# A change to a kernel

A Trainium2 kernel in raw Bass. Each change is traced through the code before it is run; then its result is given, and at the end why.

## The inputs

From the reference program:

~~~python
D_MODEL = 1024
BATCH = 1
SEQ = 256
DEPTH = 2
POOL_WINDOWS = (2, 4, 8, 16)
N_POOL_GROUPS = 4
POOL_GROUP_DIM = 64
POOL_WIDTH = N_POOL_GROUPS * POOL_GROUP_DIM
DIFF_HEADS = 6
DIFF_HEAD_DIM = 64
DIFF_V_DIM = 2 * DIFF_HEAD_DIM
DIFF_QK = 2 * DIFF_HEADS * DIFF_HEAD_DIM
DIFF_WIDTH = DIFF_HEADS * DIFF_V_DIM
DIFF_QBLOCK = 128
CONV_CH = 256
CONV_WIDTH = 31
MOBA_HEADS = 6
MOBA_HEAD_DIM = 128
MOBA_WIDTH = MOBA_HEADS * MOBA_HEAD_DIM
MOBA_BLOCK = 256
MOBA_TOPK = 3
MOBA_QCHUNK = 16
MIX_WIDTH = POOL_WIDTH + DIFF_WIDTH
AB_IN = POOL_WIDTH + 2 * DIFF_QK + DIFF_WIDTH
CD_IN = 2 * CONV_CH + 3 * MOBA_WIDTH
D_FF = -(-8 * D_MODEL // (3 * 256)) * 256
N_AB = (DEPTH + 1) // 2
N_CD = DEPTH // 2
EPS = 1e-6
NEG = -1e30
kernel_name = "hybrid_pool_diffattn_conformer_moba_trunk"
_drawn_inputs = setup_inputs
def setup_inputs(seed: int = 0) -> dict:
    key = jax.random.key(seed)
    ks = jax.random.split(key, 20)
    f32 = jnp.float32
    def nrm(k, shape, s):
        return jax.random.normal(k, shape, f32) * s
    return {
        "x": nrm(ks[0], (BATCH, SEQ, D_MODEL), 1.0),
        "norm_mix_g": 1.0 + nrm(ks[1], (DEPTH, D_MODEL), 0.02),
        "norm_ffn_g": 1.0 + nrm(ks[2], (DEPTH, D_MODEL), 0.02),
        "norm_final_g": 1.0 + nrm(ks[3], (D_MODEL,), 0.02),
        "ab_w_in": nrm(ks[4], (N_AB, D_MODEL, AB_IN), D_MODEL ** -0.5),
        "ab_w_out": nrm(ks[5], (N_AB, MIX_WIDTH, D_MODEL), MIX_WIDTH ** -0.5),
        "pool_w": nrm(ks[6], (N_AB, N_POOL_GROUPS, POOL_GROUP_DIM, POOL_GROUP_DIM), POOL_GROUP_DIM ** -0.5),
        "pool_scale": 1.0 + nrm(ks[7], (N_AB, POOL_WIDTH), 0.02),
        "diff_lambda": nrm(ks[8], (N_AB, 4, DIFF_HEAD_DIM), 0.1),
        "diff_subln_g": 1.0 + nrm(ks[9], (N_AB, DIFF_V_DIM), 0.02),
        "cd_w_in": nrm(ks[10], (N_CD, D_MODEL, CD_IN), D_MODEL ** -0.5),
        "cd_w_out": nrm(ks[11], (N_CD, MIX_WIDTH, D_MODEL), MIX_WIDTH ** -0.5),
        "conv_w": nrm(ks[12], (N_CD, CONV_WIDTH, CONV_CH), CONV_WIDTH ** -0.5),
        "conv_b": nrm(ks[13], (N_CD, CONV_CH), 0.02),
        "conv_ln_g": 1.0 + nrm(ks[14], (N_CD, CONV_CH), 0.02),
        "conv_ln_b": nrm(ks[15], (N_CD, CONV_CH), 0.02),
        "ffn_w_gate": nrm(ks[16], (DEPTH, D_MODEL, D_FF), D_MODEL ** -0.5),
        "ffn_w_up": nrm(ks[17], (DEPTH, D_MODEL, D_FF), D_MODEL ** -0.5),
        "ffn_w_down": nrm(ks[18], (DEPTH, D_FF, D_MODEL), D_FF ** -0.5),
    }
def setup_inputs(seed=0):
    import zlib
    import numpy as np
    out = dict(_drawn_inputs(seed))
    spreads = {}
    factors = {'norm_ffn_g': 3.253,
     'norm_final_g': 3.013,
     'pool_scale': 7.182,
     'diff_subln_g': 3.933,
     'conv_b': 5.781,
     'conv_ln_g': 8.0,
     'conv_ln_b': 8.0}
    for name, (base, spread) in spreads.items():
        noise = np.random.default_rng([zlib.crc32(name.encode()), seed]).standard_normal(out[name].shape)
        drawn = base * np.exp(spread * noise) if base else spread * noise
        out[name] = __import__('jax').numpy.asarray(drawn.astype(out[name].dtype))
    for name, factor in factors.items():
        out[name] = (out[name] * factor).astype(out[name].dtype)
    return out
~~~

## The kernel

This version passes the check below. Parts that the changes do not touch are left out, as marked.

~~~python
import math
from contextlib import ExitStack
import concourse.bass as bass
from concourse import mybir
F32 = mybir.dt.float32
F32R = mybir.dt.float32r
BF16 = mybir.dt.bfloat16
ALU = mybir.AluOpType
ACT = mybir.ActivationFunctionType
AX_X = mybir.AxisListType.X
P = 128
HALVES = 2
# ... lines 13 to 20 left out
SLAB = 2048
PARTED = 4
FIRST_SLABS = 2
FIRST_PARTS = 3
RAW_SLOTS = 3
SLOTS = 6
LOADS = 2
# ... lines 28 to 36 left out
def trunk(nc, x, x_cols, norm_mix_g, norm_ffn_g, norm_final_g, params_in, slabs, out):
    SEQ, D = x.shape
    KC = D // P
# ... lines 40 to 55 left out
    def in_register(i):
        return not isinstance(i, int)
    def unit_no(i, half):
        return 2 * half + i if i < 2 else 2 * i + half
    def up_slab(l, i):
        return ffn0[l] + 2 * i if not in_register(i) and i < 2 else ffn0[l] + 3 * i - 1
    def down_slab(l, i):
        return ffn0[l] + 3 * i + (4 if in_register(i) or i < NCH - 1 else 2)
    ctx = ExitStack()
    with ctx:
        def sb(name, shape, dt=F32):
            return ctx.enter_context(nc.sbuf_tensor(name, shape, dt))
        def sem(name):
            return ctx.enter_context(nc.semaphore(name))
        raw = sb("raw", [P, RAW_SLOTS, SLAB])
        w_hi = sb("w_hi", [P, SLOTS, SLAB], F32R)
        w_lo = sb("w_lo", [P, SLOTS, SLAB], F32R)
        xT = sb("xT", [P, KC, 2, HALVES, P], F32R)
        yT_hi = sb("yT_hi", [P, HALVES, KC, P], F32R)
        yT_lo = sb("yT_lo", [P, HALVES, KC, P], F32R)
        h = sb("h", [P, HALVES, D])
        xn = sb("xn", [P, D])
        gain = sb("gain", [P, D])
        v = sb("v", [P, HALVES, WIDTH])
        qk_sb = sb("qk_sb", [P, 2, 2, SEQ])
        work = sb("work", [P, 12, P])
        probT = sb("probT", [P, 2, 3, P])
        o_sb = sb("o_sb", [P, HALVES, 2, P])
        branch = sb("branch", [P, 4, TAPS - 1 + SEQ])
        per_count = sb("per_count", [P, 2, SEQ])
        u_sb = sb("u_sb", [P, HALVES, POOL])
        params = sb("params", [P, params_in.shape[1]])
        chan_half = sb("chan_half", [P, 2, 2])
        ident = sb("ident", [P, P])
        ident_b = sb("ident_b", [P, P], BF16)
        mask_b = sb("mask_b", [P, 4, P], BF16)
        sumsq = sb("sumsq", [P, 5])
        rows = sb("rows", [P, 3, SEQ])
        rscale = sb("rscale", [P, HALVES])
        power = sb("power", [P, 4])
        meansq = sb("meansq", [P, 4])
        rstd = sb("rstd", [P, 4])
        rmax = sb("rmax", [P, 8])
        nmax = sb("nmax", [P, 8])
        sums = sb("sums", [P, 8])
        coef = sb("coef", [P, 8])
        rsum = sb("rsum", [P, 8])
        osq = sb("osq", [P, 4])
        lam_t = sb("lam_t", [P, 4])
        stats = sb("stats", [P, HALVES, 6])
        mv = sb("mv", [P, HALVES, 2])
        bank = ctx.enter_context(nc.psum_tensor("bank", [P, 8, 512], F32))
        pw_sb = params[:, 0:P].rearrange("p (g d) -> p g d", g=2)
        subg = params[:, P:2 * P]
        lam_in = params[:, 2 * P:4 * P].rearrange("p (a n) -> p a n", a=4)
        chan = params[:, 4 * P:].rearrange("p (c n) -> p c n", c=2)
        rb = rows[:, 2, :].rearrange("p (n t) -> p n t", n=HALVES)
        rT = rows[:, 0:2, :]
        first_cols = rows[:, 0:2, :].rearrange("p s t -> p (s t)")[:, 0:KC + SEQ]
        gcol = first_cols[:, 0:KC]
        x_rest = h[:, :, :].rearrange("p n d -> p (n d)").rearrange("p (k t) -> p k t", k=KC)
        x_in = [first_cols[:, KC:KC + SEQ]] + [x_rest[:, k, :] for k in range(1, KC)]
        cols_of = x_cols[:, KC:].rearrange("p (k t) -> p k t", k=KC)
        p0 = work[:, 0:4, :]
        p1 = work[:, 4:12, :].rearrange("p (m b) k -> p m (b k)", b=2)
        tmp_t = work[:, 0:4, :].rearrange("p (n b) k -> p n (b k)", b=2)
        tmp_a = work[:, 4:8, :].rearrange("p (n b) k -> p n (b k)", b=2)
        xT_hi, xT_lo = (xT[:, :, s, :, :].rearrange("p k n t -> p n k t") for s in range(2))
        act_sb = work[:, 0:4, :].rearrange("p (n b) k -> p n (b k)", b=2)
        gate_up = work[:, 4:12, :].rearrange("p (n m b) k -> p n m (b k)", n=2, m=2)
        actT_hi = yT_hi[:, :, 0:4, :]
        actT_lo = yT_lo[:, :, 0:4, :]
        UPAD = 16
        u_in = branch[:, 0:2, 0:UPAD + SEQ]
        u_even = branch[:, 2:4, 0:UPAD + SEQ]
        u_odd = xn[:, 0:2 * (UPAD + SEQ)].rearrange("p (b t) -> p b t", b=2)
        dT = u_sb
        qT, kT = qk_sb[:, 0, :, :], qk_sb[:, 1, :, :]
        gained = qk_sb[:, :, :, :].rearrange("p m s t -> p m (s t)")
        ln = xn[:, 0:HALFD].rearrange("p (n t) -> p n t", n=2)
        PAD = TAPS - 1
        conv_in = branch[:, 0:2, 0:PAD + SEQ]
        conv_acc = branch[:, 2:4, 0:SEQ]
        x_loaded = [sem(f"x_loaded{i}") for i in range(HALVES)]
        cols_loaded = [sem(f"cols_loaded{i}") for i in range(4)]
        col0_hi = sem("col0_hi")
        cols_hi = sem("cols_hi")
        cols_lo = sem("cols_lo")
        rows_made = sem("rows_made")
        rows_t = sem("rows_t")
        rows_copied = sem("rows_copied")
        gain_loaded = sem("gain_loaded")
# ... lines 148 to 153 stand in the diff
        slab_used = sem("slab_used")
        part_hi = sem("part_hi")
        part_lo = sem("part_lo")
        consts = sem("consts")
        acc_done = sem("acc_done")
        edge_done = sem("edge_done")
        h_added = sem("h_added")
        squared = sem("squared")
        pow_asked = sem("pow_asked")
        pow_done = sem("pow_done")
        normed = sem("normed")
        gain_used = sem("gain_used")
        last_scaled = sem("last_scaled")
        normed_t = sem("normed_t")
        xt_hi = sem("xt_hi")
        xt_lo = sem("xt_lo")
        nat_done = sem("nat_done")
        nat_copied = sem("nat_copied")
        q_done = sem("q_done")
        q_copied = sem("q_copied")
        k_copied = sem("k_copied")
        q_half = sem("q_half")
        k_done = sem("k_done")
        scored = sem("scored")
        map_scored = sem("map_scored")
        nmax_ready = sem("nmax_ready")
        exp_done = sem("exp_done")
        probs_ready = sem("probs_ready")
        prob_t = sem("prob_t")
        probT_a = sem("probT_a")
        probT_b = sem("probT_b")
        o_done = sem("o_done")
        o_squared = sem("o_squared")
        o_ready = sem("o_ready")
        y_t = sem("y_t")
        y_hi = sem("y_hi")
        y_lo = sem("y_lo")
        y_half_lo = sem("y_half_lo")
        lam_exp = sem("lam_exp")
        branch_t = sem("branch_t")
        branch_act = sem("branch_act")
        branch_dve = sem("branch_dve")
        branch_lo = sem("branch_lo")
        pooled = sem("pooled")
        conv_step = sem("conv_step")
        up_done = sem("up_done")
        tanh_done = sem("tanh_done")
        gated = sem("gated")
        act_ready = sem("act_ready")
        act_t = sem("act_t")
        summed = sem("summed")
        at_hi = sem("at_hi")
        at_lo = sem("at_lo")
        dve_chain = sem("dve_chain")
        POWS = ([("norm", 0, 0), ("norm", 0, 1)] + [("head", j, 0) for j in range(3)]
                + [("norm", st, hf) for st in (1, 2) for hf in range(2)]
                + [("ln", 0, 0)] + [("norm", st, hf) for st in (3, 4) for hf in range(2)])
        def pow_no(kind, a, b=0):
# ... lines 212 to 217 stand in the diff
        TURNED = [2 * j + half for j in EDGE for half in range(HALVES)]
        def up_no(l, i):
            return len(EDGE) * l + EDGE.index(i) + 1
        def turn_no(l, n):
            return len(TURNED) * l + TURNED.index(n) + 1
        def sum_no(l, n):
            return 2 * (NCH - len(EDGE)) * l + n - 3
        def part_no(s, p=0):
            return FIRST_PARTS * s + p + 1 if s < FIRST_SLABS else FIRST_SLABS * (FIRST_PARTS - 1) + s + 1
        block = ctx.enter_context(nc.Block())
        @block.sync
        def _(sp):
            def into_slot(s):
                if in_register(s) or s >= RAW_SLOTS:
                    sp.wait_ge(lo_ready, s - RAW_SLOTS + 1)
# ... lines 233 to 245 stand in the diff
                    sp.dma_start(raw[:, s, c0:c0 + 256], slabs[s, :, c0:c0 + 256]).then_inc(raw_loaded[s], 16)
                if s == 0:
                    sp.dma_start(x_rest[:, 4:KC, :], cols_of[:, 4:KC, :]).then_inc(cols_loaded[3], 16)
            def load_gain(st):
                g = [norm_ffn_g[0:1, :], norm_mix_g[1:2, :], norm_ffn_g[1:2, :], norm_final_g][st - 1]
                if st > 1:
                    sp.wait_ge(normed, norm_no(st))
                sp.dma_start(gain[:, :], g.broadcast_to([P, D])).then_inc(gain_loaded, 16)
            def load_mix_in(l):
                for s in range(mix0[l], out0[l]):
                    if s < FIRST_SLABS:
                        load_first(s)
                    else:
                        load(s)
                    if s == NAT[0] + 1:
                        load_x()
                        sp.dma_start(params[:, :], params_in).then_inc(params_loaded, 16)
            def load_ffn(l):
                f = ffn0[l]
                for s in range(f, f + 5):
                    load(s)
                with sp.Fori(2, NCH) as i:
                    for a in range(3):
                        load(up_slab(l, i) + a, up_slab(l, 2) + a)
                load(f + 3 * NCH - 1)
            def load_x():
                sp.wait_ge(cols_lo, KC)
                for half in range(HALVES):
                    sp.dma_start(h[:, half, :], x[half * P:(half + 1) * P, :]).then_inc(x_loaded[half], 16)
            for l in range(2):
                load_mix_in(l)
                load_gain(2 * l + 1)
                for s in range(out0[l], ffn0[l]):
                    load(s)
                load_ffn(l)
                load_gain(2 * l + 2)
            for b in range(2):
                c = slice(b * HALFD, (b + 1) * HALFD)
                sp.wait_ge((normed, last_scaled)[b], (norm_no(4) + 1, 1)[b])
                sp.dma_start(out[0:P, c], h[:, 0, c]).then_inc(out_stored, 16)
            sp.wait_ge(normed, norm_no(4) + 2)
            sp.dma_start(out[P:2 * P, 3 * D // 4:], h[:, 1, 3 * D // 4:]).then_inc(out_stored, 16)
            sp.wait_ge(normed, norm_no(4) + 3)
            sp.wait_ge(last_scaled, 2)
            sp.dma_start(out[P:2 * P, 0:3 * D // 4], h[:, 1, 0:3 * D // 4]).then_inc(out_stored, 16)
            sp.wait_ge(out_stored, 16 * 2 * HALVES)
        @block.gpsimd
        def _(pool):
            made = [0]
            def step(ins):
                made[0] += 1
                ins.then_inc(consts, 1)
                pool.wait_ge(consts, made[0])
            step(nc.gpsimd.memset(power[:, :], -0.5))
            step(nc.gpsimd.memset(ident[:, :], 0.0))
            step(nc.gpsimd.affine_select(out=ident[:, :], in_=ident[:, :], compare_op=ALU.not_equal, fill=1.0,
                                         base=0, pattern=[[-1, P]], channel_multiplier=1))
            assert made[0] == IDENT_MADE
            step(nc.gpsimd.tensor_copy(ident_b[:, :], ident[:, :]))
            step(nc.gpsimd.memset(mask_b[:, :, :], 0.0))
            step(nc.gpsimd.affine_select(out=mask_b[:, :, :], in_=mask_b[:, :, :], compare_op=ALU.is_ge, fill=NEG,
                                         base=0, pattern=[[0, 4], [-1, P]], channel_multiplier=1))
            pool.wait_ge(cols_lo, KC)
            step(nc.gpsimd.memset(u_in[:, :, 0:UPAD], 0.0))
            for g, w in enumerate(POOL_WINDOWS):
                r = slice(64 * (g % 2), 64 * (g % 2) + 64)
                step(nc.gpsimd.memset(per_count[r, g // 2, :], 1.0 / w))
                for t in range(w - 1):
                    step(nc.gpsimd.memset(per_count[r, g // 2, t:t + 1], 1.0 / (t + 1)))
            assert made[0] == CONSTS_MADE
            for n, (kind, a, b) in enumerate(POWS):
                pool.wait_ge(pow_asked, n + 1)
                if kind == "norm":
                    o, i, e = rstd[:, b:b + 1], meansq[:, b:b + 1], power[:, 0:1]
                elif kind == "head":
                    o, i, e = osq[:, :], osq[:, :], power[:, :]
                else:
                    o, i, e = rstd[:, 2:4], meansq[:, 2:4], power[:, 0:2]
                nc.gpsimd.tensor_tensor(o, i, e, ALU.pow).then_inc(pow_done, 1)
        @block.scalar
        def _(act):
# ... lines 327 to 346 stand in the diff
                for k in ks:
                    act.wait_ge(cols_loaded[min(k, 2 + k // 4)], 16)
                    A(xT_hi[:, :, k, :], x_in[k].rearrange("p (n t) -> p n t", n=HALVES), ACT.Copy,
                      scale=gcol[:, k:k + 1]).then_inc(cols_hi, 1)
            def split_his(*slabs):
                for s in slabs:
                    if s < SLABS:
                        split_hi(s)
            def norm_squares(st, half):
                for b in range(2):
                    if st == 0:
                        if b == 0:
                            act.wait_ge(x_loaded[half], 16)
                    else:
                        act.wait_ge(h_added, 4 * (st - 1) + 2 * half + b + 1)
                    if b == 1 or half == 1 or st > 0:
                        act.wait_ge(squared, 4 * st + 2 * half + b)
                    A(xn[:, b * HALFD:(b + 1) * HALFD], h[:, half, b * HALFD:(b + 1) * HALFD], ACT.Square,
                      accum_out=sumsq[:, 2 * half + b:2 * half + b + 1]).then_inc(squared, 1)
            def norm_hi(st, half, blocks=(0, 1)):
                for b in blocks:
                    act.wait_ge(normed_t, norm_no(st, half, b) + 1)
                    A(xT_hi[:, half, 4 * b:4 * b + 4, :], bank[:, 6 + b, :].rearrange("p (k t) -> p k t", k=4),
                      ACT.Copy).then_inc(xt_hi, 1)
            def q_evac(g, sub=0):
                l, j = divmod(g, 3)
                if g == 0:
                    act.wait_ge(*((q_done, 1) if sub == 0 else (slab_used, mix0[0] + NAT[0] + 2)))
                    A(qT[:, sub, :], bank[:, Q_FIRST[sub], 0:SEQ], ACT.Copy).then_inc((q_half, q_copied)[sub], 1)
                    return
                act.wait_ge(q_done, g + 1)
                last = A(qT.rearrange("p s t -> p (s t)"), bank[:, QK_BANKS[l][j][0], :], ACT.Copy)
                if l == 1:
                    if j == 0:
                        last.then_inc(q_half, 1)
                    act.wait_ge(slab_used, mix0[l] + NAT[l] + 2 * j + 2)
                    last = A(kT.rearrange("p s t -> p (s t)"), bank[:, 5, :], ACT.Copy)
                last.then_inc(q_copied, 1)
            def exps(l, j):
                g, maps = 3 * l + j, 4 if l == 0 else 2
                scale = [rscale[:, 0:1], rscale[:, 1:2]] if l == 0 else [float(HD) ** -0.5] * 2
                b0, *b1 = SCORE_BANKS[j]
                act.wait_ge(nmax_ready, 2 * g + 1)
                for m in range(maps):
                    last = A(p0[:, m, :], bank[:, b0, m * P:(m + 1) * P], ACT.Exp, bias=nmax[:, m:m + 1],
                             scale=scale[0], accum_out=sums[:, m:m + 1])
                last.then_inc(exp_done, 1)
                act.wait_ge(nmax_ready, 2 * g + 2)
                for m in range(maps):
                    sub, i = divmod(m, maps // 2)
                    c = sub * 256
                    last = A(p1[:, m, :], bank[:, b1[i], c:c + 256], ACT.Exp,
                             bias=nmax[:, 4 + m:5 + m], scale=scale[1], accum_out=sums[:, 4 + m:5 + m])
                last.then_inc(exp_done, 1)
            def probT_evac(l, j):
                g = 3 * l + j
                for hd in range(1 + l):
                    act.wait_ge(prob_t, 2 * g + hd + 1)
                    A(probT[:, hd, :, :].rearrange("p b q -> p (b q)"), bank[:, PROB_T_BANKS[j][hd], 0:3 * P],
                      ACT.Copy).then_inc(probT_a, 1)
            def o_squares(j):
                act.wait_ge(o_done, j + 1)
                for i in range(4):
                    last = A(o_sb[:, i // 2, i % 2, :], bank[:, OUT_BANK[j], i * P:(i + 1) * P], ACT.Square,
                             accum_out=osq[:, i:i + 1])
                last.then_inc(o_squared, 1)
            def y_hi_evac(l, j):
                act.wait_ge(y_t, 3 * l + j + 1)
                A(yT_hi[:, :, 2 + 2 * j:4 + 2 * j, :],
                  bank[:, Y_BANK[l][j], :].rearrange("p (h k t) -> p h k t", h=2, k=2), ACT.Copy).then_inc(y_hi, 1)
            def mix0_act():
                split_his(4, 5)
                for half in range(HALVES):
                    norm_squares(0, half)
                split_his(6)
                for half in range(HALVES):
                    act.wait_ge(pow_done, pow_no("norm", 0, half))
                    act.wait_ge(slab_used, 2)
                    A(v[:, half, 0:512], bank[:, 4 + half, :], ACT.Copy, scale=rstd[:, half:half + 1])\
                        .then_inc(nat_copied, 1)
                for half in range(HALVES):
                    act.wait_ge(slab_used, 4)
                    A(u_sb[:, half, :], bank[:, 6 + half, 0:POOL], ACT.Copy, scale=rstd[:, half:half + 1])
                    A(v[:, half, 512:768], bank[:, 6 + half, 256:512], ACT.Copy, scale=rstd[:, half:half + 1])\
# ... lines 431 to 488 left out
                act.wait_ge(branch_t, 3)
                A(conv_in[:, :, PAD:PAD + SEQ], bank[:, 6, :].rearrange("p (c t) -> p c t", c=2), ACT.Copy,
                  scale=0.5).then_inc(branch_act, 1)
                last_v_evac(0)
                split_his(m + 9)
                last_v_evac(1)
                split_his(m + 10)
                q_evac(3)
                split_his(o)
                exps(1, 0)
                split_his(o + 1)
                q_evac(4)
                probT_evac(1, 0)
                y_hi_evac(1, 0)
                exps(1, 1)
                split_his(o + 2, o + 3)
                q_evac(5)
                probT_evac(1, 1)
                y_hi_evac(1, 1)
                exps(1, 2)
                split_his(f)
                probT_evac(1, 2)
                split_his(f + 1)
                y_hi_evac(1, 2)
                act.wait_ge(branch_t, 5)
                for c in range(2):
                    A(conv_in[:, c, 0:SEQ], bank[:, 5, c * 256:(c + 1) * 256], ACT.Tanh,
                      bias=chan_half[:, c, 1:2], scale=chan_half[:, c, 0:1]).then_inc(branch_act, 1)
                act.wait_ge(branch_dve, CONV_SWISHED)
                A(yT_hi[:, :, 0:2, :].rearrange("p h c t -> p c h t"),
                  conv_acc.rearrange("p c (h t) -> p c h t", h=2), ACT.Copy, scale=0.5).then_inc(branch_act, 1)
                split_his(f + 2)
            def last_squares():
                for n, c in enumerate((slice(0, HALFD), slice(HALFD, HALFD + 256))):
                    act.wait_ge(h_added, 15 + n)
                    act.wait_ge(squared, 18 + n)
                    A(xn[:, c], h[:, 1, c], ACT.Square, scale=float(D) ** -0.5, accum_out=sumsq[:, 2 + n:3 + n])\
                        .then_inc(squared, 1)
            def last_scale(half):
                act.wait_ge(pow_done, pow_no("norm", 4, half))
                act.wait_ge(gain_used, 2 + half)
                c = slice(0, HALFD) if half else slice(HALFD, 2 * HALFD)
                A(h[:, half, c], gained[:, 1 - half, :], ACT.Copy, scale=rstd[:, half:half + 1]).then_inc(last_scaled, 1)
            def ffn_act(l):
                U = 2 * NCH * l
                def tanh(i, half, p):
                    if half == 0:
                        act.wait_ge(up_done, up_no(l, i))
                    else:
                        act.wait_ge(slab_used, up_slab(l, i) + 2)
                    A(tmp_t[:, p, :], bank[:, 4 + p, 0:256], ACT.Tanh, scale=0.5).then_inc(tanh_done, 1)
                def at_hi_evac(n, p, ip, half):
                    act.wait_ge(act_t, turn_no(l, n))
                    A(actT_hi[:, half, 2 * ip:2 * ip + 2, :].rearrange("p k t -> p (k t)"),
                      bank[:, 6 + p, 0:256], ACT.Copy).then_inc(at_hi, 1)
                f = ffn0[l]
                norm_squares(2 * l + 1, 0)
                norm_hi(2 * l + 1, 0)
                split_his(f + 3)
                norm_squares(2 * l + 1, 1)
                tanh(0, 0, 0)
                norm_hi(2 * l + 1, 1)
                split_his(f + 4)
                tanh(1, 0, 1)
                at_hi_evac(0, 0, 0, 0)
                split_his(f + 5)
                tanh(0, 1, 0)
                split_his(f + 6, f + 7)
                at_hi_evac(1, 1, 1, 0)
                tanh(1, 1, 1)
                at_hi_evac(2, 0, 0, 1)
                at_hi_evac(3, 1, 1, 1)
                def gate_tanh(n, q):
                    act.wait_ge(summed, sum_no(l, n))
                    A(act_sb[:, q, :], gate_up[:, q, 0, :], ACT.Tanh, scale=0.5).then_inc(tanh_done, 1)
                def act_hi(n, q, ip):
                    act.wait_ge(act_ready, U + n + 1)
                    A(actT_hi[:, :, 2 * ip + q, :], act_sb[:, q, :].rearrange("p (h t) -> p h t", h=HALVES),
                      ACT.Copy).then_inc(at_hi, 1)
                def chunk(i, p):
# ... lines 569 to 575 stand in the diff
                    act_hi(2 * i, 0, p)
                    split(2)
                    gate_tanh(2 * i + 1, 1)
                    act_hi(2 * i + 1, 1, p)
                with act.Fori(2, NCH - 1, 2) as i:
                    chunk(i, 0)
                    chunk(i + 1, 1)
                last = NCH - 1
                nxt, st = f + 3 * NCH, 2 * l + 2
                if l == 0:
                    split_his(nxt - 1)
                    tanh(last, 0, 0)
                    split_his(nxt, nxt + 1)
                    norm_squares(st, 0)
                    split_his(nxt + 2)
                    tanh(last, 1, 1)
                    if l == 0:
                        norm_hi(st, 0, (0,))
                    at_hi_evac(2 * last + 1, 1, last % 2, 1)
                    if l == 0:
                        norm_hi(st, 0, (1,))
                    split_his(nxt + 3)
                    norm_squares(st, 1)
                else:
                    split_his(nxt - 1)
                    gate_tanh(2 * last, 0)
                    act_hi(2 * last, 0, last % 2)
                    gate_tanh(2 * last + 1, 1)
                    act_hi(2 * last + 1, 1, last % 2)
                    norm_squares(st, 0)
                    last_scale(0)
# ... lines 607 to 613 stand in the diff
                for p in range(FIRST_PARTS):
                    if s or p:
                        cols_his(4 * s + p)
                    part_his(s, p)
                cols_his(4 * s + FIRST_PARTS)
                split_his(s)
            split_his(2, 3)
            mix0_act()
            ffn_act(0)
            mix1_act()
            ffn_act(1)
        @block.vector
        def _(dve):
            V = nc.vector
            chain = [0]
            def link(ins):
                chain[0] += 1
                ins.then_inc(dve_chain, 1)
                dve.wait_ge(dve_chain, chain[0])
            def split_lo(s, static=None):
                t = s if static is None else static
                parted = static is None and s < PARTED
                if parted and s >= FIRST_SLABS:
                    part_los(s)
                dve.wait_ge(hi_ready, s + 1)
                c = slice((FIRST_PARTS * 512 if s < FIRST_SLABS else SLAB // 2) if parted else 0, SLAB)
                V.tensor_tensor(w_lo[:, t % SLOTS, c], raw[:, t % RAW_SLOTS, c],
                                w_hi[:, t % SLOTS, c].bitcast(F32), ALU.subtract).then_inc(lo_ready, 1)
            def split_lo_half(s, n):
                dve.wait_ge(hi_ready, s + 1)
                c = slice(n * SLAB // 2, (n + 1) * SLAB // 2)
                part = V.tensor_tensor(w_lo[:, s % SLOTS, c], raw[:, s % RAW_SLOTS, c],
                                       w_hi[:, s % SLOTS, c].bitcast(F32), ALU.subtract)
                if n:
                    part.then_inc(lo_ready, 1)
            def part_los(s, p=0):
                dve.wait_ge(part_hi, part_no(s, p))
                c = slice(p * 512, (p + 1) * 512) if s < FIRST_SLABS else slice(0, SLAB // 2)
                V.tensor_tensor(w_lo[:, s, c], raw[:, s % RAW_SLOTS, c], w_hi[:, s, c].bitcast(F32), ALU.subtract)\
                    .then_inc(part_lo, 1)
            def split_los(*slabs):
                for s in slabs:
                    if s < SLABS:
                        split_lo(s)
            def cols_los(*ks):
                for k in ks:
                    if k == 0:
                        dve.wait_ge(cols_loaded[0], 16)
                        V.tensor_scalar(xT_hi[:, :, 0, :], x_in[0].rearrange("p (n t) -> p n t", n=HALVES), gcol[:, 0:1],
                                        None, ALU.mult).then_inc(col0_hi, 1)
                        dve.wait_ge(col0_hi, 1)
                    else:
                        dve.wait_ge(cols_hi, k)
                    V.scalar_tensor_tensor(xT_lo[:, :, k, :], x_in[k].rearrange("p (n t) -> p n t", n=HALVES),
                                           gcol[:, k:k + 1], xT_hi[:, :, k, :].bitcast(F32), ALU.mult, ALU.subtract)\
                        .then_inc(cols_lo, 1)
            def norm_rows():
                for half in range(HALVES):
                    n = 2 * half
                    dve.wait_ge(squared, n + 2)
                    link(V.tensor_scalar(meansq[:, half:half + 1], sumsq[:, n:n + 1], D * EPS, None, ALU.add))
                    V.tensor_scalar(meansq[:, half:half + 1], meansq[:, half:half + 1], sumsq[:, n + 1:n + 2],
                                    1.0 / D, ALU.add, ALU.mult).then_inc(pow_asked, 1)
                for half in range(HALVES):
                    dve.wait_ge(pow_done, pow_no("norm", 0, half))
                    last = V.tensor_scalar(rb[:, half, :], ident[:, :], 0.0, rstd[:, half:half + 1], ALU.mult, ALU.add)
                last.then_inc(rows_made, 1)
                link(V.tensor_scalar(rscale[:, :], rstd[:, 0:HALVES], float(64) ** -0.5, None, ALU.mult))
            def norm_add(st, half):
                for b in range(2):
                    if half and b:
                        dve.wait_ge(slab_used, (ffn0[0], mix0[1], ffn0[1], SLABS)[st - 1])
                    else:
                        dve.wait_ge(acc_done, 3 * (st - 1) + 2 * half + b + 1)
                    hp = h[:, half, b * HALFD:(b + 1) * HALFD]
                    V.tensor_tensor(hp, bank[:, 2 * half + b, :], hp, ALU.add).then_inc(h_added, 1)
                    if st == 4:
                        dve.wait_ge(gain_loaded, 16 * st)
                        dve.wait_ge(h_added, 4 * (st - 1) + 2 * half + b + 1)
                        V.tensor_tensor(gained[:, b, :], hp, gain[:, b * HALFD:(b + 1) * HALFD],
                                        ALU.mult).then_inc(gain_used, 1)
            def norm_scale(st, half, meanwhile=None):
# ... lines 696 to 711 left out
                for b in range(2):
                    c = slice(b * HALFD, (b + 1) * HALFD)
# ... lines 714 to 718 left out
            def last_columns():
                edge = slice(HALFD + 256, 2 * HALFD)
# ... lines 721 to 738 left out
                for c in (slice(3 * D // 4, D), slice(HALFD, 3 * D // 4)):
# ... lines 740 to 755 left out
            def maxima(l, j):
# ... lines 757 to 765 left out
                negated(slice(0, maps), 0).then_inc(nmax_ready, 1)
# ... lines 767 to 770 left out
                negated(slice(4, 4 + maps), 1).then_inc(nmax_ready, 1)
            def combine(j):
                for q, pq in ((0, p0), (1, p1)):
                    dve.wait_ge(exp_done, 2 * j + q + 1)
                    c = slice(4 * q, 4 * q + 4)
# ... lines 776 to 973 left out
            def ffn_dve(l):
# ... lines 975 to 1031 left out
                def chunk(i, p):
                    s = up_slab(l, i) + 3
                    static = up_slab(l, 2 + p) + 3
                    pair_sum(i, 0)
                    split_lo(s, static)
                    swiglu(2 * i, 0)
                    split_lo(s + 1, static + 1)
                    act_lo(2 * i, 0, p)
                    pair_sum(i, 1)
                    split_lo(s + 2, static + 2)
# ... lines 1042 to 1080 left out
            for s in range(FIRST_SLABS):
                for p in range(FIRST_PARTS):
                    cols_los(4 * s + p)
                    part_los(s, p)
                cols_los(4 * s + FIRST_PARTS)
# ... lines 1086 to 1092 left out
        def _(pe):
# ... lines 1094 to 1097 left out
            def split_product(o, st_hi, st_lo, mv_hi, mv_lo, first, last):
                T.matmul(o, st_hi, mv_lo, start=first, stop=False)
# ... lines 1100 to 1103 left out
            def unit(s, static, half, b, width=512, slabs=2, release=False, done=None, st=None,
                     midway=None):
                per = KC // slabs
                for k in range(KC):
                    if k == KC // 2 and midway:
                        midway()
                    if st is not None and k % 4 == 0:
# ... lines 1111 to 1113 left out
                    hi, lo = w_part(static + k // per, (k % per) * width, width)
# ... lines 1115 to 1120 left out
            def first_unit(s, b0):
                def split_done(parted, done, t, k):
                    if t < FIRST_SLABS and k % 4 < FIRST_PARTS:
# ... lines 1124 to 1126 left out
                    elif k % 4 == (FIRST_PARTS if t < FIRST_SLABS else 2):
# ... lines 1128 to 1170 left out
            def first_qk_chunk():
                (q0, kb), q1 = QK_BANKS[0][0], Q_FIRST[1]
                first, second = range(KC // 2), range(KC // 2, KC)
                qk_tile(0, 0, 2, kb, 0, first)
                qk_tile(0, 0, 0, q0, 0, first)
# ... lines 1176 to 1188 left out
            def scores(l, j):
# ... lines 1190 to 1199 left out
                if l == 0:
                    T.matmul(bank[:, b0, :].rearrange("p (m k) -> p m k", m=4), ident_b[:, :], mask_b[:, :, :],
                             start=True, stop=False)
                    def early(i, sub):
                        r, c = slice(64 * i, 64 * i + 64), (2 * sub + i) * P
                        return T.matmul(bank[:, b0, c:c + P], qT[r, sub, 0:P], kT[r, sub, 0:P], start=False, stop=i + sub == 2)
                    def late(i, sub):
                        r, c = slice(64 * i, 64 * i + 64), 256 * sub
# ... lines 1208 to 1247 left out
            def weigh_values(l, j):
                for hd in range(2):
# ... lines 1250 to 1253 left out
                    head = slice((2 * j + hd) * P, (2 * j + hd + 1) * P)
# ... lines 1255 to 1270 left out
            def rows_product(s, static, half, b, act_hi, act_lo, first, last_slab):
                pe.wait_ge(lo_ready, s + 1)
                for k in range(2):
                    hi, lo = w_part(static, k * D + b * HALFD, HALFD)
                    last = split_product(bank[:, 2 * half + b, :], act_hi[:, k, :], act_lo[:, k, :],
                                         hi, lo, first and k == 0, last_slab and k == 1)
# ... lines 1277 to 1300 left out
            def pool_map():
                pe.wait_ge(pooled, 1)
                for g in range(4):
                    r = slice(64 * (g % 2), 64 * (g % 2) + 64)
# ... lines 1305 to 1399 left out
            def ffn(l):
                U, f = 2 * NCH * l, ffn0[l]
                def up(i, half, n, static, st=None, midway=None):
                    if in_register(n) or n >= 2:
                        pe.wait_ge(act_ready, U + n - 1)
                    unit(up_slab(l, i), static, half, 4 + (half if in_register(i) or i >= 2 else i),
                         release=half == 1, done=up_done, st=st, midway=midway)
                def transposes(n, p):
                    pe.wait_ge(act_ready, U + n + 1)
                    if in_register(n) or n >= 2:
# ... lines 1410 to 1414 left out
                def down(i, n, static, half, ip, first=False, final=False, between=None, blocks=(0, 1)):
                    pe.wait_ge(at_lo, U + n + 1)
                    for b in blocks:
                        rows_product(down_slab(l, i), static, half, b, actT_hi[:, half, 2 * ip:2 * ip + 2, :],
                                     actT_lo[:, half, 2 * ip:2 * ip + 2, :], first, final)
# ... lines 1420 to 1430 left out
                down(0, 0, f + 4, 0, 0, first=True)
                down(0, 2, f + 4, 1, 0, first=True)
                transposes(3, 1)
                def pair(s, static, b):
                    pe.wait_ge(lo_ready, s + 1)
                    for m in range(2):
                        for k in range(KC):
                            hi, _ = w_part(static, 2 * k * P + m * P, P)
                            T.matmul(bank[:, b + m, :], hi, xT[:, k, :, :, :], start=k == 0, stop=False)
                        for k in range(KC):
                            _, lo = w_part(static, 2 * k * P + m * P, P)
# ... lines 1442 to 1498 left out
def kernel(**inputs):
# ... lines 1500 to 1516 left out
    def columns(k0, nk, *blocks):
        return _np.concatenate([m[k0 * 128:(k0 + nk) * 128, c:c + w].reshape(nk, 128, w).transpose(1, 0, 2)
                                for m, c, w in blocks], axis=2).reshape(128, SLAB)
    def rows(m, r):
        return m[r:r + 256].reshape(2, 128, 1024).transpose(1, 0, 2).reshape(128, SLAB)
# ... lines 1522 to 1553 left out
~~~

## The check

Each version is built for the chip and then run in the instruction-level simulator with its race detector on. The run must end, and the outputs must be finite and agree with the reference within bounds. A version can fail by a data race, a semaphore race, a deadlock, NaN or inf, wrong values, a read of memory that it has not written, or a refusal by the build. The simulator fills memory that was never written with NaN and refuses most reads of bytes that still belong to an earlier tile.

## Change 1, to the kernel above

~~~diff
--- before.py
+++ after.py
@@ -148,6 +148,7 @@
         params_loaded = sem("params_loaded")
         out_stored = sem("out_stored")
         raw_loaded = [sem(f"raw_loaded{i}") for i in range(RAW_SLOTS)]
+        half_loaded = [sem(f"half_loaded{i}") for i in range(PARTED - FIRST_SLABS)]
         first_loaded = [sem(f"first_loaded{i}") for i in range(FIRST_SLABS * FIRST_PARTS)]
         hi_ready = sem("hi_ready")
         lo_ready = sem("lo_ready")
@@ -212,6 +213,8 @@
             return POWS.index((kind, a, b)) + 1
         def slot(s):
             return s % SLOTS
+        def own_half(s):
+            return 16 * (s >= FIRST_SLABS and s % RAW_SLOTS != 1)
         def norm_no(st, half=0, b=0):
             return 4 * (st - 1) + 2 * half + b
         EDGE = (0, 1, NCH - 1)
@@ -233,13 +236,17 @@
             def load(s, static_slot=None):
                 t = s if static_slot is None else static_slot
                 into_slot(s)
-                for c in (slice(0, SLAB // 2), slice(SLAB // 2, SLAB)):
+                for n in range(2):
+                    c = slice(n * SLAB // 2, (n + 1) * SLAB // 2)
+                    own = not in_register(s) and s < PARTED and n == 0
                     sp.dma_start(raw[:, t % RAW_SLOTS, c], slabs[bass.ds(s, 1), :, c].rearrange("o p n -> p (o n)"))\
-                        .then_inc(raw_loaded[t % RAW_SLOTS], 16)
+                        .then_inc(half_loaded[s - FIRST_SLABS] if own else raw_loaded[t % RAW_SLOTS], 16)
             def load_first(s):
                 for p in range(FIRST_PARTS):
                     c = slice(p * 512, (p + 1) * 512)
                     sp.dma_start(raw[:, s, c], slabs[s, :, c]).then_inc(first_loaded[FIRST_PARTS * s + p], 16)
+                    if s == 0 and p == 0:
+                        sp.dma_start(x_rest[:, 1, :], cols_of[:, 1, :]).then_inc(cols_loaded[1], 16)
                     if s == 0 and p == 1:
                         sp.dma_start(x_rest[:, 2:4, :], cols_of[:, 2:4, :]).then_inc(cols_loaded[2], 16)
                 for c0 in range(FIRST_PARTS * 512, SLAB, 256):
@@ -327,20 +334,19 @@
             A = nc.scalar.activation
             def split_hi(s, static_slot=None, turn=None):
                 t = s if static_slot is None else static_slot
+                if static_slot is None and FIRST_SLABS <= s < PARTED:
+                    part_his(s)
                 act.wait_ge(raw_loaded[t % RAW_SLOTS],
-                            16 * LOADS * (s // RAW_SLOTS + 1) if turn is None else turn)
+                            16 * LOADS * (s // RAW_SLOTS + 1) - own_half(s) if turn is None else turn)
                 if static_slot is not None or s >= SLOTS:
                     act.wait_ge(slab_used, s - SLOTS + 1)
                 if static_slot is None and s < PARTED:
-                    if s >= FIRST_SLABS:
-                        part_his(s)
                     c = slice(FIRST_PARTS * 512 if s < FIRST_SLABS else SLAB // 2, SLAB)
                     A(w_hi[:, s, c], raw[:, s % RAW_SLOTS, c], ACT.Copy).then_inc(hi_ready, 1)
                 else:
                     A(w_hi[:, t % SLOTS, :], raw[:, t % RAW_SLOTS, :], ACT.Copy).then_inc(hi_ready, 1)
             def part_his(s, p=0):
-                if s < FIRST_SLABS:
-                    act.wait_ge(first_loaded[FIRST_PARTS * s + p], 16)
+                act.wait_ge(first_loaded[FIRST_PARTS * s + p] if s < FIRST_SLABS else half_loaded[s - FIRST_SLABS], 16)
                 c = slice(p * 512, (p + 1) * 512) if s < FIRST_SLABS else slice(0, SLAB // 2)
                 A(w_hi[:, s, c], raw[:, s % RAW_SLOTS, c], ACT.Copy).then_inc(part_hi, 1)
             def cols_his(*ks):
@@ -569,7 +575,7 @@
                     s, static = up_slab(l, i) + 3, up_slab(l, 2 + p) + 3
                     def split(a):
                         first = (static + a) // RAW_SLOTS + 1
-                        split_hi(s + a, static + a, 16 * LOADS * (i + (first - 2 - p)))
+                        split_hi(s + a, static + a, 16 * LOADS * (i + (first - 2 - p)) - own_half(static + a))
                     split(0)
                     gate_tanh(2 * i, 0)
                     split(1)
@@ -607,7 +613,6 @@
                     last_squares()
                     last_scale(1)
             act.dma_start(first_cols, x_cols[:, 0:KC + SEQ]).then_inc(cols_loaded[0], 16)
-            act.dma_start(x_rest[:, 1, :], cols_of[:, 1, :]).then_inc(cols_loaded[1], 16)
             act.wait_ge(consts, 1)
             A(lam_t[:, 0:1], power[:, 0:1], ACT.Copy)
             for s in range(FIRST_SLABS):
~~~

### Trace

1. The diff, hunk by hunk.
   - Hunk 1 adds two semaphores, `half_loaded[0..1]`.
   - Hunk 2 adds `own_half(s)`, which gives 16 for `s >= 2` with `s % 3 != 1`, else 0.
   - Hunk 3 sends the first-half load of slabs 2 and 3 to `half_loaded[s - 2]` instead of `raw_loaded[t % 3]`. It also adds the DMA of `x_rest[:, 1, :]` on the sync queue, after part 0 of slab 0.
   - Hunk 4 puts `part_his(s)` in front of the `raw_loaded` wait, lowers that wait by `own_half(s)`, and makes `part_his` wait on `half_loaded` for slabs 2 and 3.
   - Hunk 5 subtracts `own_half(static + a)` from the register wait in `chunk`.
   - Hunk 6 removes the `x_rest[:, 1, :]` DMA from the scalar queue.

2. Build-time legality of the new names. `half_loaded` has `PARTED - FIRST_SLABS` = 2 entries, indexed 0 and 1 for s = 2, 3. In the load loop s is a register, yet `own = not in_register(s) and s < PARTED and n == 0` stops at its first term, and the conditional then picks `raw_loaded[t % RAW_SLOTS]` without evaluating the other index. `own_half(s)` in `split_hi` sits inside `... - own_half(s) if turn is None else turn`. That parses as (count minus own) if turn is None, so a register s with a turn never reaches it. In `chunk`, `static + a` is a plain int. The guard `static_slot is None and FIRST_SLABS <= s < PARTED` likewise stops early for register slabs. The printed declarations are under the 256 semaphores on the core, of which some are reserved.

3. The slices. `slice(n * SLAB // 2, (n + 1) * SLAB // 2)` gives 0:1024 and 1024:2048, the same columns as the removed tuple. Source and destination shapes stay [128, 1024].

4. Counts on the three raw slots for the first trips. `load_first` puts two 256-column loads on `raw_loaded[s]`, so slabs 0 and 1 each add 32.
   - Slot 0: slab 0 brings 32, slab 3 adds only 16 (total 48), slab 6 brings 80. The waits are 32, 32*2-16 = 48 and 32*3-16 = 80.
   - Slot 1: slabs 1, 4 and 7 bring 32, 64 and 96; `own_half` is 0 there, so the waits match.
   - Slot 2: slab 2 brings 16 and slab 5 brings 48. The waits are 32-16 = 16 and 64-16 = 48.
   Every wait equals the complete total for its slab. It can neither hang for a missing 16 nor open early.

5. Could a partial increment of a later DMA fill a lowered count? The Trainium skill's DMA page says a count shared by two DMAs in flight may be met before the earlier one lands. For slab 2 the wait is 16, and only its second half increments `raw_loaded[2]` until slab 5. Slab 5 is issued after `sp.wait_ge(lo_ready, s - RAW_SLOTS + 1)` = 3. The third `lo_ready` comes from `split_lo(2)`, which follows `dve.wait_ge(hi_ready, 3)`, and that increment follows the scalar engine's wait of 16. For slot 0, slab 3 is held by `lo_ready` 1, after the wait of 32, and slab 6 by `lo_ready` 4, after the wait of 48. No foreign increment can reach either wait.

6. The register waits. Sizes derived from the inputs are 10 slabs for the first input projection and 4 for its output, so `ffn0[0]` = 14, with D_FF/256 = 11 = NCH.
   - First trip, i = 2, p = 0: `static` = 19 + 3 = 22. For a = 0, `first` = 8 and the wait is 32*(2+6) = 256; slot 1 holds eight slabs (1..22), 256. For a = 1, slab 23: 256-16 = 240, and slot 2 has 8*32-16 = 240. For a = 2, slab 24: 32*9-16 = 272, and slot 0 has 9*32-16 = 272.
   - Middle trip, `chunk(5, 1)`: s = 31, `static` = 25, `first` = 9, wait 32*(5+6) = 352; slot 1 has eleven slabs, 352.
   - Last trip, `chunk(9, 1)`, a = 2: slab 45, `static` 27, `first` 10, wait 32*16-16 = 496; slot 0 has sixteen slabs minus 16, 496.
   Since s and `static` differ by multiples of 3, the correction keyed on `static + a` is also right for layer 1 and for any other `ffn0`. Subtracting a constant from a register expression is a form already in `s - SLOTS + 1` and `3 * i - 1`.

7. Does the early `part_his` read bytes that have not landed? For slab 2 it copies `raw[:, 2, 0:1024]` after `half_loaded[0]` reaches 16, the full increment of exactly the DMA that writes those columns. For slab 3 it copies `raw[:, 0, 0:1024]` after `half_loaded[1]` is 16. The remaining columns 1024:2048 are copied after the `raw_loaded` wait, whose total covers the second half. The two waits together cover the slab.

8. Readers downstream of the first half. `part_los(2)` waits `part_no(2)` = 2*2+2+1 = 7 on `part_hi`. The scalar engine makes six parts for slabs 0 and 1, then the seventh for slab 2 and the eighth for slab 3, an order the hunk does not change. `part_hi` 7 follows the `half_loaded[0]` wait, so the vector engine's direct read of `raw` is covered. `hi_ready` still rises once per slab, after the part.

9. Reuse of the raw slot. Is the overwrite by slab 5 ordered after the first-half DMA of slab 2, now that `raw_loaded` no longer carries it? The chain is `half_loaded[0]`, then the scalar copy with `part_hi`, then the `part_los` wait, then `split_lo(2)` with `lo_ready` 3, then the sync wait. The vector queue is strict FIFO, so the later subtraction with its `lo_ready` follows the part read in that queue. Slab 6 into slot 0 closes the same way through `half_loaded[1]` and `lo_ready` 4. `w_hi` slots 2 and 3 are fresh for s < 6, so `slab_used` does not matter to the moved part.

10. The moved column DMA. It writes `x_rest[:, 1, :]`, part of `h`, and increments `cols_loaded[1]` by 16 once; the scalar copy of the line is gone, so the total stays 16. The reader is `cols_his(1)`: `min(1, 2 + 0)` = 1, waiting 16 on `cols_loaded[1]`. `cols_los(1)` reads the same column after `cols_hi` 1. Overwriting `h` comes in `load_x`, after `cols_lo` reaches KC. Queue order between DMAs is not relied upon.

11. Could the move deadlock the start? The scalar engine runs `part_his(0, 0)` on `first_loaded[0]`, then `cols_his(1)`. The sync stream issues slab 0 part 0 and then column 1, with no wait ahead of them, since `load_first` has none. Column 0 still comes by the scalar queue. `load_x` stands at `s == NAT[0] + 1`, whose value is in left-out lines, but its `cols_lo` wait is unchanged and column 1 is issued at slab 0, before it. No cycle forms.

12. Weighing. Values are untouched: the same copies and subtractions run on the same columns. The riskiest new access is the early scalar read of slab 3's first half in the reused raw slot 0, closed by `half_loaded[s - FIRST_SLABS], 16` with `into_slot` behind the load. The permanent 16 deficit on slots 0 and 2 is closed by `own_half` at both printed wait sites. Left-out lines could hold another `raw_loaded` wait, but none is printed. The forecast is a pass.

Verdict before the run: it passes the check (chance of passing: 93 in 100).

### Result

The version failed with a data race.

~~~text
RaceCondition: Single-core race (core 0)
READ(rows) without proper synchronization with prior op WRITE(rows) that updates cols_loaded0 to 16, but this READ only waited on cols_loaded0 >= 0. The prior op is SDMA packets on HWDGE queue of Activation (qActDynamicHW) engines 0,1,2,3,4,5,6,7,8,9,10,11,12,13,14,15 (#0 on engine 0).
Prior Instruction I-417 : ACT DMACopy out=[dt.float32@rows_set:[[768, 128], [1, 264]]] in=[dt.float32@in_x_cols_set:[[2056, 128], [1, 264]]] queue=qActDynamicHW mode=Copy oob_is_err=True cce_op=AluOpType.bypass single_packet=False ant_dge_precooked=True  update:S[cols_loaded0]+=16
Current Instruction I-423 : ACT Activation wait:S[cols_loaded1]>=16 out=[dt.float32r@xT_set+512:[[4096, 128], [1, 256]]] in=[dt.float32@h_set+256:[[2048, 128], [1, 256]], 0, dt.float32@rows_set+1:[[768, 128], [1, 1]], 0] func=ActivationFunctionType.Copy  update:S[cols_hi]++1
~~~

## Trying a fix

I-423 is the scalar engine's copy of column 1: it reads `h_set+256`, which is `x_rest[:, 1, :]`, and `rows_set+1`, which is `gcol[:, 1:2]`. The gain columns lie in `first_cols`, written by I-417 (8 + 256 = 264 elements) under `cols_loaded[0]`, yet `cols_his(1)` waits only on `cols_loaded[1]`. Before the change both DMAs stood in that order on the Activation queue, 128 partitions each, so the second's 16 strongly ordered increments implied the first's data. Removing `act.dma_start(x_rest[:, 1, :], ...)` and issuing it from sync severed that; step 10 missed it. A repair must give the scalar engine its own wait on `cols_loaded[0]` before its first use of `gcol`. In `cols_his` at k = 1 it also covers later columns without holding `part_his(0, 0)`. The vector engine already waits in `cols_los(0)`.

~~~diff
--- before.py
+++ after.py
@@ -352,4 +352,6 @@
             def cols_his(*ks):
                 for k in ks:
+                    if k == 1:
+                        act.wait_ge(cols_loaded[0], 16)
                     act.wait_ge(cols_loaded[min(k, 2 + k // 4)], 16)
                     A(xT_hi[:, :, k, :], x_in[k].rearrange("p (n t) -> p n t", n=HALVES), ACT.Copy,
~~~

The scalar engine now waits for all 16 increments of the only DMA on `cols_loaded[0]`, so the gain columns have landed before any scaled copy, and later columns follow in that queue. The same engine issues that DMA earlier without a wait on its result, so no cycle forms, and no count changes. The remaining risk is a second race in the half-slab loads or in a left-out line; steps 4, 5 and 9 support the former. Chance of passing: 92 in 100.

The patched version passed the check.

The run confirms that the wait on `cols_loaded[0]` was the one missing and that the half-slab counts hold in the simulator; the patched version was not run on a chip. The patch cures the fault and keeps every hunk of the change. The scalar engine now stops before column 1 until the gain columns land. The same wait ahead of `part_his(0, 0)` would also serve, but would hold that copy too. A wait of the scalar engine's own is not the only repair, although the try says that a repair must give it one: by the DMA rules below, issuing the `first_cols` DMA from the sync queue ahead of column 1 would restore the old order as well (not run).

## Why change 1 failed

By the Trainium skill's DMA page, a semaphore increment lands only after every earlier write from that SDMA engine. With column 1 behind the gain columns on the same rings, k = 16 for both, a full `cols_loaded[1]` covered both. The sync queue has other rings, served round-robin, so that order is gone.

A chip would be exposed as well: by those DMA rules nothing makes `gcol` land first, so stale scales are possible (not run).

The trace in hindsight. Step 10 went wrong. It named the reader of column 1, checked "waiting 16 on `cols_loaded[1]`" and ended with "Queue order between DMAs is not relied upon." It traced only the moved bytes and did not list the other operand of that instruction, `scale=gcol[:, k:k + 1]`. Queue order was exactly what the passing kernel relied on for it.

The printed scalar start-up shows the gap: `part_his(0, 0)` waits on `first_loaded[0]`, then `cols_his(1)` on `cols_loaded[1]`. The vector engine's `dve.wait_ge(cols_loaded[0], 16)` does not hold the scalar engine.

Step 11 noticed that "Column 0 still comes by the scalar queue" but asked only about deadlock. Step 12 carried the gap into its forecast: it named the early read of slab 3's first half as the riskiest new access, and the race lay in the read of `gcol`. The slab counts in steps 4 and 6 recount correctly; they concern another part of the change, which the patched version keeps.

To carry over. When a DMA moves to another issuing queue, list every operand of the instructions that are ordered by a wait on its semaphore, and find another ordering for any operand whose own DMA was covered only by standing earlier on the old queue, on SDMA engines that the moved DMA also used.
